# A change to a kernel

A Trainium2 kernel in raw Bass. Each change is traced through the code before it is run; then its result is given, and at the end why.

## The inputs

From the reference program:

~~~python
D_MODEL = 2048
BATCH = 1
SEQ = 256
DEPTH = 2
CHUNK = 64
N_MIXERS = 3
NORM_EPS = 1e-6
NEG = -1e30
D_FF = -(-8 * D_MODEL // (3 * 256)) * 256
CONV_WIDTH = 31
MLA_HEADS = D_MODEL // 128
Q_LORA_RANK = 512
KV_LORA_RANK = 512
QK_NOPE_DIM = 128
QK_ROPE_DIM = 64
V_HEAD_DIM = 128
MLA_ROPE_THETA = 10000.0
Q_BLOCK = 128
SWA_HEAD_DIM = 64
SWA_HEADS = D_MODEL // SWA_HEAD_DIM
SWA_KV_HEADS = SWA_HEADS // 8
WINDOW = 128
WINDOW_CHUNKS = WINDOW // CHUNK
SWA_ROPE_THETA = 150000.0
N_CONV_LAYERS = len(range(0, DEPTH, N_MIXERS))
N_MLA_LAYERS = len(range(1, DEPTH, N_MIXERS))
N_SWA_LAYERS = len(range(2, DEPTH, N_MIXERS))
kernel_name = 'hybrid_chunk_causal_conv_mla_swa_encoder'
~~~

The reference program's inputs, by name, type and shape:

~~~text
x: float32 [1, 256, 2048]
positions: int32 [1, 256]
attn_norm_g: float32 [2, 2048]
ffn_norm_g: float32 [2, 2048]
final_norm_g: float32 [2048]
conv_w_pw1: float32 [1, 2048, 4096]
conv_b_pw1: float32 [1, 4096]
conv_w_dw: float32 [1, 31, 2048]
conv_b_dw: float32 [1, 2048]
conv_ln_g: float32 [1, 2048]
conv_ln_b: float32 [1, 2048]
conv_w_pw2: float32 [1, 2048, 2048]
conv_b_pw2: float32 [1, 2048]
mla_w_dq: float32 [1, 2048, 512]
mla_q_norm_g: float32 [1, 512]
mla_w_uq: float32 [1, 512, 3072]
mla_w_dkv: float32 [1, 2048, 576]
mla_kv_norm_g: float32 [1, 512]
mla_w_ukv: float32 [1, 512, 4096]
mla_w_o: float32 [1, 2048, 2048]
swa_w_qkv: float32 [0, 2048, 2560]
swa_b_qkv: float32 [0, 2560]
swa_sinks: float32 [0, 32]
swa_w_o: float32 [0, 2048, 2048]
swa_b_o: float32 [0, 2048]
ffn_w_gate: float32 [2, 2048, 5632]
ffn_w_up: float32 [2, 2048, 5632]
ffn_w_down: float32 [2, 5632, 2048]
~~~

## The kernel

This version passes the check below. Parts that the changes do not touch are left out, as marked.

~~~python
from contextlib import ExitStack
import numpy as np
import concourse.bass as bass
from concourse import mybir
from concourse.alu_op_type import AluOpType as ALU
F32 = mybir.dt.float32
F32R = mybir.dt.float32r
I32 = mybir.dt.int32
ACT = mybir.ActivationFunctionType
AX = mybir.AxisListType
P = 128
D = 2048
S = 256
TT = S // P
KT = D // P
DFF = 5632
CH = 512
GK = 4
KG = KT // GK
# ... lines 20 to 24 left out
CC = D // CH
# ... lines 26 to 32 left out
WHOLE = 2
# ... lines 34 to 39 left out
LT = LORA // P
QH = NOPE + ROPE
# ... lines 42 to 55 left out
Q1, Q3, Q5, D0, D1, Q6, D2, Q7, D3, Q2, G2, Q4, G3, U2, U3 = range(15)
# ... lines 57 to 87 left out
R_ATTN, R_FFN, R_LNG, R_LNB, R_BDW, R_QN, R_KVN = 0, 32, 64, 80, 96, 112, 116
R_ALL = 120
# ... lines 90 to 102 left out
def encoder(nc, x, positions, attn_norm_g, ffn_norm_g, final_norm_g, conv_w_pw1, conv_b_pw1, conv_w_dw,
# ... lines 104 to 106 left out
    with ctx:
        def sb(name, shape, dt=F32):
            return ctx.enter_context(nc.sbuf_tensor(name, shape, dt))
        def sem(name):
            return ctx.enter_context(nc.semaphore(name))
        resid = sb("resid", [P, TT, D])
        with nc.sbuf_tensor("s_hi", [P, 4, GK, P], F32R) as s_hi:
            with nc.sbuf_tensor("s_lo", [P, 4, GK, P], F32R) as s_lo:
                pass
        ytmp = sb("ytmp", [P, TT, D])
        x_hi = sb("x_hi", [P, KT, S], F32R)
        with nc.sbuf_tensor("x_f", [P, WHOLE * GK, S], F32) as x_f:
            pass
        x_lo = sb("x_lo", [P, KT, S], F32R)
        raw = sb("raw", [P, RING, GK * CH])
        w_hi = sb("w_hi", [P, RING, GK * CH], F32R)
        w_lo = sb("w_lo", [P, RING, GK * CH], F32R)
        with nc.sbuf_tensor("diag_last", [P, 2, PE_TAPS_LAST, P], F32) as diag_last:
# ... lines 125 to 128 left out
        scratch = sb("scratch", [P, 3584])
        ident = sb("ident", [P, P])
        tap_col = sb("tap_col", [P, TAPS, KT])
        vec_col = sb("vec_col", [P, R_ALL])
        bias1_col = sb("bias1_col", [P, 2 * KT])
# ... lines 134 to 141 left out
        rstd = sb("rstd", [P, 2])
        newton = sb("newton", [P, 2])
        bn = sb("bn", [P, TT, HALVES, 6])
        mv = sb("mv", [P, TT, 2])
        shift = sb("shift", [P, TT])
        nmax = sb("nmax", [P, 4])
        esum = sb("esum", [P, 4])
        erec = sb("erec", [P, 4])
        ps = ctx.enter_context(nc.psum_tensor("ps", [P, 8, 512], F32))
# ... lines 151 to 156 stand in the diff
        acc = scratch[:, o:o + CM * S].rearrange("p (m s) -> p m s", m=CM)
        glu_sig = scratch[:, o + CM * S:o + 2 * CM * S].rearrange("p (m s) -> p m s", m=CM)
        z_buf, z_sig, z_act = [scratch[:, 1024 * n:1024 * n + 1024].rearrange("p (b f) -> p b f", b=2)
                               for n in range(3)]
        ff_sig = scratch[:, 0:1024].rearrange("p (t f) -> p t f", t=TT)
        ff_h = scratch[:, 1024:2048].rearrange("p (t f) -> p t f", t=TT)
        x_sum = scratch[:, 0:2048].rearrange("p (k s) -> p k s", k=2 * GK)
        s_sum = ytmp[:, 1, :].rearrange("p (n k s) -> p n k s", n=4, k=GK)
        q1, q5, q167 = [scratch[:, 2048 + CH * n:2560 + CH * n] for n in range(3)]
        qT = scratch[:, 0:512].rearrange("p (a s) -> p a s", a=2)
        kT = scratch[:, 512:1024].rearrange("p (a s) -> p a s", a=2)
        v_sb = scratch[:, 1024:1536].rearrange("p (t f) -> p t f", t=TT)
        q_raw = scratch[:, 1536:1792]
        prob = scratch[:, 2048:2816].rearrange("p (a f) -> p a f", a=2)
        pT = scratch[:, 2816:3584].rearrange("p (a f) -> p a f", a=2)
        krT = ytmp[:, 1, 1024:1280]
        mask = ytmp[:, 1, 1280:1664]
        rope_a = ytmp[:, 0, 1024:1280]
        rope_b = ytmp[:, 0, 1280:1536]
        lat_junk = ytmp[:, 0, 1024:1536]
        swap = ytmp[:, 1, 1792:1920]
        twice = ytmp[0:ROPE, 0, 1536:1664]
        swap_twice = ytmp[0:ROPE, 0, 1664:1792]
        k_raw = ytmp[0:ROPE, 0, 1792:2048]
        rstd_rows = ytmp[:, 0, 1792:2048].rearrange("p (t c) -> p t c", t=TT)
        c_q = ytmp[:, :, 0:LORA]
        c_kv = ytmp[:, :, LORA:2 * LORA]
        out_t = out[0].rearrange("(t p) d -> p t d", p=P)
        def hi32(ap):
            return ap.bitcast(F32)
        x_in = [sem(f"x_in{t}") for t in range(TT)]
# ... lines 188 to 199 left out
        consts = sem("consts")
        vec_t = sem("vec_t")
        vec_done = sem("vec_done")
        chain = sem("chain")
        turn_ready = sem("turn_ready")
        rope_ready = sem("rope_ready")
        sq_act = sem("sq_act")
        rstd_ready = sem("rstd_ready")
# ... lines 208 to 215 stand in the diff
        glu_done = sem("glu_done")
        conv_step = sem("conv_step")
        diag_done = sem("diag_done")
        row_done = sem("row_done")
        conv_tr = sem("conv_tr")
        prod_done = sem("prod_done")
        prod_added = sem("prod_added")
# ... lines 223 to 251 left out
        qr_zero = sem("qr_zero")
# ... lines 253 to 275 left out
        def wait_lo(eng, g, i=None, per=0):
            if KG <= g < G_ADDED:
                eng.wait_ge(lo_added[g % RING], 16 * (g // KG if g % KG >= WHOLE else 1))
# ... lines 279 to 317 left out
        def _(sp):
# ... lines 319 to 330 left out
            x_t = x[0].rearrange("(t p) d -> p t d", p=P)
            for t in range(TT):
                sp.dma_start(resid[:, t, :], x_t[:, t, :]).then_inc(x_in[t], 16)
            w1 = conv_w_pw1[0].rearrange("(k p) (h n) -> p k h n", p=P, h=2)
            def pw1_loads(s):
                for j in range(KG):
# ... lines 337 to 342 left out
                    dst = raw[:, slot, :].rearrange("p (k h n) -> p k h n", k=GK, h=2)
# ... lines 344 to 361 left out
            def ffn_loads(l):
# ... lines 363 to 375 left out
                for n, w in ((0, wg), (1, wu)):
                    for j in range(KG):
                        f_load(KG * n + j, tile_rows(w, slice(GK * j, GK * j + GK), slice(0, CH)))
# ... lines 379 to 396 left out
            for j in range(KG):
                load(tile_rows(mla_w_dq[0], slice(GK * j, GK * j + GK), slice(0, CH)), G_DQ + j)
            for j in range(KG):
                load(tile_rows(mla_w_dkv[0], slice(GK * j, GK * j + GK), slice(0, CH)), G_DKV + j)
            load(tile_rows(mla_w_dkv[0], slice(0, KT), slice(LORA, LORA + ROPE)), G_KR, cols=ROPE, tiles=KT)
            def pair_loads(g, h, i=None, per=0, step=0):
# ... lines 403 to 405 left out
                dst = raw[:, slot, 0:LT * 2 * QH].rearrange("p (k n) -> p k n", k=LT)
                for part, r0, r1 in ((slice(0, 2 * NOPE), 0, NOPE), (slice(2 * NOPE, 2 * QH), NOPE, QH)):
                    for a in range(2):
                        col = base * (2 * QH) + 2 * QH * h + QH * a + r0
                        n0 = part.start + (r1 - r0) * a
                        sp.dma_start(dst[:, :, n0:n0 + r1 - r0], tile_rows(mla_w_uq[0], slice(0, LT), bass.ds(col, r1 - r0))
# ... lines 412 to 421 left out
            for t in range(TT):
                sp.wait_ge(rows_dve, t + 1)
                sp.dma_start(out_t[:, t, D // 2:], ytmp[:, t, D // 2:]).then_inc(stored, 16)
            sp.wait_ge(stored, 16 * 2 * TT)
        @block.gpsimd
        def _(pool):
            pool.memset(ident[:, :], 0.0).then_inc(consts, 1)
            pool.wait_ge(consts, 1)
# ... lines 430 to 435 stand in the diff
                slot = g % RING
                pool.wait_ge(neg_done, split_no(g) - SPLIT + 1)
                pool.dma_start(hi32(w_lo[:, slot, :]), raw[:, slot, :], accum_op=ALU.add).then_inc(lo_added[slot], 16)
            def conv_sums(s):
                u = s % 2
                both = acc[:, 2 * u:2 * u + 2, :].rearrange("p m s -> p (m s)")
                for n in range(1, PROD_TAPS[s]):
# ... lines 443 to 450 left out
            for s in range(HALVES):
                if s == HALVES - 1:
                    for j in range(WHOLE):
                        conv_low(G_PW2 + j)
                    conv_low(G_PW2 + WHOLE)
                else:
                    conv_low(G_PW1 + KG * (s + 1) + WHOLE)
# ... lines 458 to 469 left out
            pool.wait_ge(rstd_ready, RSTD[3])
            pool.wait_ge(prod_added, PROD_ADD[HALVES])
            half = ROPE // 2
            eye = ident[:, :].rearrange("p (h r) -> p h r", h=2)
            swap2 = swap.rearrange("p (h r) -> p h r", h=2)
            pool.tensor_scalar(swap2[:, :, 0:half], eye[:, :, half:ROPE], -1.0, None, ALU.mult).then_inc(swaps, 1)
            pool.tensor_copy(swap2[:, :, half:ROPE], eye[:, :, 0:half]).then_inc(swaps, 1)
            pool.wait_ge(swaps, 2)
            for n in range(2):
                pool.tensor_copy(twice[:, ROPE * n:ROPE * n + ROPE], ident[0:ROPE, 0:ROPE]).then_inc(swaps, 1)
# ... lines 480 to 486 left out
            for idx, (n, t) in enumerate(FINAL):
                pool.wait_ge(out_added, ADDED[5] + TT * CC * (FC - 1) + idx + 1)
                pool.tensor_tensor(ytmp[:, t, CH * n:CH * n + CH], resid[:, t, CH * n:CH * n + CH],
                                   row_bc[:, CH * n:CH * n + CH], ALU.mult).then_inc(scaled_g, 1)
        @block.scalar
        def _(act):
            for n, (dst, src) in enumerate(small_inputs()):
                act.dma_start(dst, src).then_inc(vec_in if n < VECS else small_in, 16)
            act.wait_ge(consts, 2)
            act.activation(esum[:, 0:1], ident[:, 0:1], ACT.Square).then_inc(warm, 1)
            act.wait_ge(warm, 1)
            def hi(g, i=None, per=0):
                slot = g % RING
                act.wait_ge(raw_in[slot], val(LANDED * (g // RING + 1), i, LANDED * per // RING))
                if G_DQ <= g < G_DQ + RING:
                    wait_f_used(act, 0, F_LAST + g - G_DQ)
                elif g >= KG and not in_float32(g - RING):
                    act.wait_ge(group_used, val(g - RING + 1, i, per))
                act.activation(w_hi[:, slot, :], raw[:, slot, :], ACT.Copy).then_inc(hi_done, 1)
            def hi_and_negative(g):
# ... lines 507 to 525 stand in the diff
                    if kk % 2 == 0:
                        act.wait_ge(x_tr, XT[norm] + k // 2 + 1)
                    act.activation(x_hi[:, k, :], ps[:, TBANK[norm][n] + kk // 2, S * (kk % 2):S * (kk % 2) + S],
                                   ACT.Copy, scale=vec_col[:, gain + k:gain + k + 1]).then_inc(xhi_done, 1)
            def norm(norm, gain, done=0):
                for n in range(done, CC):
# ... lines 532 to 541 stand in the diff
                for w in range(PE_TAPS_LAST):
                    act.activation(diag_last[:, mm, w, :], ident[:, :], ACT.Copy,
                                   scale=tap_col[:, w, KT - 2 + mm:KT - 1 + mm]).then_inc(diag_done, 1)
            def gate_sigmoid(s):
                u = s % 2
                act.wait_ge(group_used, G_PW1 + KG * s + KG)
                if s >= 2:
                    act.wait_ge(glu_done, 2 * (s - 1))
                for mm in range(2):
                    col = KT + 2 * s + mm
                    act.activation(glu_sig[:, 2 * u + mm, :], ps[:, 2 * u + 1, S * mm:S * mm + S], ACT.Sigmoid,
                                   bias=bias1_col[:, col:col + 1]).then_inc(glu_sig_done, 1)
            def products(s, n0, n1):
                u = s % 2
                for n in range(n0, min(n1, PROD_TAPS[s])):
# ... lines 557 to 563 left out
                    for mm in range(2):
                        m, tile = 2 * u + mm, 2 * s + mm
                        act.wait_ge(glu_done, tile + 1)
                        dst = acc[:, m, :] if n == 0 else prod_slot(s, n)[:, S * mm:S * mm + S]
                        act.activation(dst, vbuf[:, m, w:w + S], ACT.Copy, scale=tap_col[:, w, tile:tile + 1]
                                       ).then_inc(prod_done, 1)
            def rows_out(s):
                for t in range(TT):
# ... lines 572 to 574 left out
                    act.activation(ytmp[:, t, CH // 2 * s:CH // 2 * (s + 1)], ps[:, conv_bank(s) + t, 0:CH // 2],
                                   ACT.Copy).then_inc(row_done, 1)
# ... lines 577 to 589 left out
            act.wait_ge(rstd_ready, 2)
            for c in range(CC):
                if c == CC - 1:
                    act.wait_ge(row_done, TT * HALVES)
                act.activation(ytmp[:, 0, CH * c:CH * c + CH], ytmp[:, 0, CH * c:CH * c + CH], ACT.Identity,
                               bias=shift[:, 0:1], scale=rstd[:, 0:1]).then_inc(y_act, 1)
            def gain_and_sigmoid(b):
                act.wait_ge(x_tr, XT[1] + b + 1)
                if b >= 2:
                    act.wait_ge(z_act_done, b - 1)
                for kk in range(2):
                    k = 2 * b + kk
                    act.activation(z_buf[:, b % 2, S * kk:S * kk + S], ps[:, b, S * kk:S * kk + S], ACT.Identity,
                                   bias=vec_col[:, R_LNB + k:R_LNB + k + 1],
                                   scale=vec_col[:, R_LNG + k:R_LNG + k + 1]).then_inc(z_done, 1)
# ... lines 605 to 607 left out
            for b in range(KT // 2):
# ... lines 609 to 611 left out
                act.activation(x_hi[:, 2 * b:2 * b + 2, :].rearrange("p k s -> p (k s)"), z_act[:, b % 2, :],
                               ACT.Copy).then_inc(xhi_done, 2)
            def f_hi(l, q):
# ... lines 615 to 621 left out
                act.activation(f_w_tile(w_hi, l, q), f_raw_tile(l, q), ACT.Copy).then_inc(f_hi_done, 1)
# ... lines 623 to 627 left out
            act.wait_ge(xlo_done, norm_counts(1) + KT)
            act.dma_start(pos_i.bitcast(I32), positions[0:1, :].to_broadcast([P, S])).then_inc(pos_in, 16)
            square(0)
            def ffn(l):
                def gate_sig(c):
                    for t in range(TT):
# ... lines 634 to 637 left out
                        act.activation(ff_sig[:, t, :], ps[:, t, :], ACT.Sigmoid,
                                       scale=rstd[:, t:t + 1]).then_inc(ff_sig_done, 1)
                def hidden(c):
                    for b in range(2):
                        act.wait_ge(ff_tr, 2 * (FC * l + c) + b + 1)
                        act.activation(a_hi[:, 0, 2 * b:2 * b + 2, :].rearrange("p k s -> p (k s)"), ps[:, 4 + b, :],
                                       ACT.Copy).then_inc(ahi_done, 1)
# ... lines 645 to 649 left out
                act.wait_ge(rstd_ready, RSTD[(2, 5)[l]])
                act.wait_ge(s_sum_done, l + 1)
                act.activation(s_hi[:, :, :, :].rearrange("p n k s -> p (n k s)"), ytmp[:, 1, :],
                               ACT.Copy).then_inc(s_hi_done, 1)
                gate_sig(0)
                parts_hi(1, Q1, Q3, Q5)
                for c in range(1, FC):
                    parts_hi(c, D0, D1)
                    wait_f_used(act, l, f_pos(c, Q1))
                    act.activation(q1, ps[:, 0, :], ACT.Copy).then_inc(q1_done, 1)
                    hidden(c - 1)
                    wait_f_used(act, l, f_pos(c, Q5))
                    act.activation(q5, ps[:, 3, :], ACT.Copy).then_inc(q5_done, 1)
                    parts_hi(c, Q6, D2, Q7, D3, Q2, G2)
                    wait_f_used(act, l, f_pos(c, Q7))
                    act.activation(q167, ps[:, 1, :], ACT.Copy).then_inc(q167_done, 1)
# ... lines 666 to 687 left out
            def latent(which, bank):
                dst = c_q if which == 0 else c_kv
                act.wait_ge(rstd_ready, RSTD[3])
                act.activation(dst[:, 0, :], ps[:, bank, :], ACT.Square, scale=rstd[:, 0:1],
                               accum_out=stat[:, 0:1]).then_inc(sq_act, 1)
                act.wait_ge(rstd_ready, 5 + which)
                act.activation(dst[:, 0, :], ps[:, bank, :], ACT.Copy, scale=rcomb[:, 0:1]).then_inc(y_act, 1)
            def latent_hi(which, bank, gain):
                for k in range(LT):
                    if k % 2 == 0:
                        act.wait_ge(lat_tr, 2 * which + k // 2 + 1)
                    act.activation(a_hi[:, which, k, :], ps[:, bank + k // 2, S * (k % 2):S * (k % 2) + S], ACT.Copy,
                                   scale=vec_col[:, gain + k:gain + k + 1]).then_inc(ahi_done, 1)
# ... lines 701 to 712 left out
            def pair_project(g, h, i=None):
                hi(g + 3, i, 4)
                act.wait_ge(group_used, val(g + 1, i, 4))
                act.activation(qT.rearrange("p a s -> p (a s)"), ps[:, 0, :], ACT.Copy).then_inc(qk_done, 1)
                hi(g + 4, i, 4)
                act.wait_ge(group_used, val(g + 2, i, 4))
                act.activation(kT.rearrange("p a s -> p (a s)"), ps[:, 2, :], ACT.Copy).then_inc(qk_done, 1)
            def pair_out(h, i=None):
                for a in range(2):
                    act.wait_ge(prob_tr, val(2 * h + a + 1, i, 4))
                    act.activation(pT[:, a, :], ps[:, 6 + a, 0:3 * P], ACT.Copy).then_inc(pT_done, 1)
                for a in range(2):
                    act.wait_ge(pv_done, val(2 * h + a + 1, i, 4))
                    dst = x_hi[:, 2 * h + a, :] if i is None else \
                        x_hi[:, bass.ds(i * 4 + 2 * h + a, 1), :].rearrange("p k s -> p (k s)")
                    act.activation(dst, ps[:, 6 + a, 0:S], ACT.Copy).then_inc(xhi_done, 1)
# ... lines 729 to 750 left out
            for idx, (n, t) in enumerate(FINAL):
                act.wait_ge(out_added, ADDED[5] + TT * CC * (FC - 1) + idx + 1)
                act.wait_ge(sq_act, SQ[5] + idx)
                act.activation(ff_sig[:, t, :], resid[:, t, CH * n:CH * n + CH], ACT.Square,
                               accum_out=ssq[:, t, n:n + 1]).then_inc(sq_act, 1)
                if (n, t) in TILE_END:
                    act.wait_ge(scaled_g, idx + 1)
                    act.wait_ge(rstd_ready, RSTD[6] + t)
                    act.activation(ytmp[:, t, 0:D // 2], ytmp[:, t, 0:D // 2], ACT.Copy,
                                   scale=rstd[:, t:t + 1]).then_inc(rows_act, 1)
                    act.wait_ge(rows_act, t + 1)
                    act.dma_start(out_t[:, t, 0:D // 2], ytmp[:, t, 0:D // 2]).then_inc(stored, 16)
        @block.vector
        def _(dve):
# ... lines 765 to 769 left out
            def lo(g, i=None, per=0):
                dve.wait_ge(hi_done, val(split_no(g) + 1, i, per))
                dve.tensor_tensor(w_lo[:, g % RING, :], raw[:, g % RING, :], hi32(w_hi[:, g % RING, :]),
                                  ALU.subtract).then_inc(lo_dve, 1)
            def f_lo(l, q):
                dve.wait_ge(f_hi_done, F_ALL * l + q + 1)
                dve.tensor_tensor(f_w_tile(w_lo, l, q), f_raw_tile(l, q), hi32(f_w_tile(w_hi, l, q)),
                                  ALU.subtract).then_inc(f_lo_done, 1)
            def inv_sqrt(root=rstd, c=slice(0, TT)):
                link(dve.tensor_scalar(newton[:, c].bitcast(I32), stat[:, c].bitcast(I32), 1, None, ALU.logical_shift_right))
                link(dve.tensor_scalar(root[:, c].bitcast(I32), newton[:, c].bitcast(I32), -1.0, float(0x5F3759DF),
                                       ALU.mult, ALU.add))
                for step in range(3):
                    link(dve.scalar_tensor_tensor(newton[:, c], root[:, c], -0.5, root[:, c], ALU.mult, ALU.mult))
                    link(dve.tensor_tensor(newton[:, c], newton[:, c], stat[:, c], ALU.mult))
                    last = dve.scalar_tensor_tensor(root[:, c], newton[:, c], 1.5, root[:, c], ALU.add, ALU.mult)
# ... lines 786 to 788 left out
            def mean_square(n, width):
                dve.wait_ge(sq_act, n)
                link(dve.tensor_scalar(stat[:, :], stat[:, :], 1.0 / width, EPS, ALU.mult, ALU.add))
            def chunk_lo(norm, n, gain):
                for kk in range(GK):
                    k = GK * n + kk
                    if kk % 2 == 0:
                        dve.wait_ge(xhi_done, norm_counts(norm) + k + 2)
                    dve.scalar_tensor_tensor(x_lo[:, k, :], ps[:, TBANK[norm][n] + kk // 2, S * (kk % 2):S * (kk % 2) + S],
                                             vec_col[:, gain + k:gain + k + 1], hi32(x_hi[:, k, :]),
                                             ALU.mult, ALU.subtract).then_inc(xlo_done, 1)
            def square_sum(norm):
                link(dve.tensor_tensor_reduce(out=ytmp[:, 1, :], in0=resid[:, 1, :], in1=resid[:, 1, :], scale=1.0,
                                              scalar=0.0, op0=ALU.mult, op1=ALU.add, accum_out=stat[:, 1:2]))
                mean_square(SQ[norm], D)
                inv_sqrt().then_inc(rstd_ready, 1)
# ... lines 805 to 825 stand in the diff
                dve.wait_ge(vec_done, 3)
            def norm(norm, gain, done=0):
                for n in range(done, CC):
                    chunk_lo(norm, n, gain)
                dve.wait_ge(out_added, ADDED[norm])
                square_sum(norm)
# ... lines 832 to 839 stand in the diff
            def conv_half(s):
                u = s % 2
                dve.wait_ge(group_used, G_PW1 + KG * s + KG)
                for mm in range(2):
                    m, tile = 2 * u + mm, 2 * s + mm
                    dve.wait_ge(glu_sig_done, tile + 1)
                    dve.scalar_tensor_tensor(vbuf[:, m, HALO:], ps[:, 2 * u, S * mm:S * mm + S],
                                             bias1_col[:, tile:tile + 1], glu_sig[:, m, :],
                                             ALU.add, ALU.mult).then_inc(glu_done, 1)
                w0 = dve_tap0(s)
                bank = [ps[:, 6 + u, S * mm:S * mm + S] for mm in range(2)]
                for w in range(w0, TAPS):
                    for mm in range(2):
                        m, tile = 2 * u + mm, 2 * s + mm
                        if w == w0:
                            dve.wait_ge(glu_done, tile + 1)
                            dve.tensor_scalar(bank[mm], vbuf[:, m, w:w + S], tap_col[:, w, tile:tile + 1],
                                              vec_col[:, R_BDW + tile:R_BDW + tile + 1],
                                              ALU.mult, ALU.add).then_inc(conv_step, 1)
                            continue
                        dve.wait_ge(conv_step, DVE_STEP[s] + 2 * (w - w0) + mm - 1)
                        dve.scalar_tensor_tensor(bank[mm], vbuf[:, m, w:w + S], tap_col[:, w, tile:tile + 1],
                                                 bank[mm], ALU.mult, ALU.add).then_inc(conv_step, 1)
# ... lines 863 to 869 left out
            def row_stats(s):
                for t in range(TT):
                    if s < HALVES - 1:
                        dve.wait_ge(row_done, TT * s + t + 1)
                        src = ytmp[:, t, CH // 2 * s:CH // 2 * (s + 1)]
                    else:
                        dve.wait_ge(conv_tr, TT * s + t + 1)
                        src = ps[:, conv_bank(s) + t, 0:CH // 2]
# ... lines 878 to 888 left out
            dve.scalar_tensor_tensor(shift[:, :], mv[:, :, 0], -1.0, rstd[:, :], ALU.mult, ALU.mult).then_inc(rstd_ready, 1)
            for c in range(CC):
                if c == CC - 1:
                    dve.wait_ge(row_done, TT * HALVES)
                dve.tensor_scalar(ytmp[:, 1, CH * c:CH * c + CH], ytmp[:, 1, CH * c:CH * c + CH], mv[:, 1, 0:1],
                                  rstd[:, 1:2], ALU.subtract, ALU.mult).then_inc(y_dve, 1)
            def silu(b):
                dve.wait_ge(z_sig_done, b + 1)
                if b >= 2:
                    dve.wait_ge(xlo_done, norm_counts(1) + 2 * b - 2)
                dve.tensor_tensor(z_act[:, b % 2, :], z_buf[:, b % 2, :], z_sig[:, b % 2, :],
                                  ALU.mult).then_inc(z_act_done, 1)
            silu(0)
            for b in range(KT // 2):
                if b < KT // 2 - 1:
                    silu(b + 1)
                dve.wait_ge(xhi_done, norm_counts(1) + 2 * b + 2)
                dve.tensor_tensor(x_lo[:, 2 * b:2 * b + 2, :].rearrange("p k s -> p (k s)"), z_act[:, b % 2, :],
                                  hi32(x_hi[:, 2 * b:2 * b + 2, :]).rearrange("p k s -> p (k s)"),
                                  ALU.subtract).then_inc(xlo_done, 2)
            def rope_angle():
                dve.wait_ge(xlo_done, norm_counts(1) + KT)
# ... lines 911 to 923 left out
            def rope_reduced(quarter, dst, n):
# ... lines 925 to 929 left out
                dve.tensor_scalar(dst[:, :], frac, 3.1415925, -3.1415925, ALU.min, ALU.max).then_inc(turn_ready, 1)
# ... lines 931 to 972 left out
            def final_rows_and_norm():
                for idx, (n, t) in enumerate(FINAL):
# ... lines 975 to 978 left out
                    if (n, t) in TILE_END:
                        dve.wait_ge(sq_act, SQ[5] + idx + 1)
                        link(dve.tensor_reduce(stat[:, t:t + 1], ssq[:, t, :], AX.X, ALU.add))
                        link(dve.tensor_scalar(stat[:, t:t + 1], stat[:, t:t + 1], 1.0 / D, EPS, ALU.mult, ALU.add))
                        inv_sqrt(c=slice(t, t + 1)).then_inc(rstd_ready, 1)
                        dve.wait_ge(rstd_ready, RSTD[6] + t)
                        dve.wait_ge(scaled_g, idx + 1)
                        dve.tensor_scalar(ytmp[:, t, D // 2:], ytmp[:, t, D // 2:], rstd[:, t:t + 1], None,
                                          ALU.mult).then_inc(rows_dve, 1)
            def ffn(l):
                def hidden(c):
                    for b in range(2):
                        dve.wait_ge(ahi_done, AHI[l] + 2 * c + b + 1)
                        dve.tensor_tensor(a_lo[:, 0, 2 * b:2 * b + 2, :].rearrange("p k s -> p (k s)"), ps[:, 4 + b, :],
                                          hi32(a_hi[:, 0, 2 * b:2 * b + 2, :]).rearrange("p k s -> p (k s)"),
                                          ALU.subtract).then_inc(alo_done, 1)
                def gate_mul(c):
                    for t in range(TT):
                        dve.wait_ge(ff_sig_done, 2 * (FC * l + c) + t + 1)
                        dve.scalar_tensor_tensor(ff_h[:, t, :], ps[:, t, :], rstd[:, t:t + 1], ff_sig[:, t, :],
                                                 ALU.mult, ALU.mult).then_inc(ff_h_done, 1)
                def up_mul(c):
                    for t in range(TT):
# ... lines 1002 to 1006 left out
                        dve.scalar_tensor_tensor(ff_h[:, t, :], ps[:, 2 + t, :], rstd[:, t:t + 1], ff_h[:, t, :],
                                                 ALU.mult, ALU.mult).then_inc(ff_h_done, 1)
# ... lines 1009 to 1014 left out
                def x_sums():
# ... lines 1016 to 1018 left out
                    dve.wait_ge(xlo_done, norm_counts((2, 5)[l]) + 2 * GK)
# ... lines 1020 to 1024 left out
                def x_sums_lo():
                    dve.wait_ge(s_hi_done, l + 1)
                    dve.tensor_tensor(s_lo[:, :, :, :].rearrange("p n k s -> p (n k s)"), ytmp[:, 1, :],
                                      hi32(s_hi[:, :, :, :]).rearrange("p n k s -> p (n k s)"),
                                      ALU.subtract).then_inc(s_done, 1)
                def mix_q1_q6(c):
# ... lines 1031 to 1036 left out
                    dve.tensor_tensor(q5, q5, ps[:, 1, :], ALU.subtract).then_inc(mixed, 1)
                    dve.wait_ge(mixed, 4 * n + 2)
                    dve.tensor_tensor(ps[:, 2, :], ps[:, 2, :], q5, ALU.add).then_inc(mixed, 1)
                def mix_q7(c):
                    dve.wait_ge(q167_done, chunk_no(l, c) + 1)
                    dve.tensor_tensor(ps[:, 3, :], ps[:, 3, :], q167, ALU.subtract).then_inc(mixed, 1)
# ... lines 1043 to 1091 left out
            def latent(which, bank):
                dst = c_q if which == 0 else c_kv
# ... lines 1094 to 1098 left out
                dve.tensor_tensor(rcomb[:, :], rlat[:, :], rstd[:, :], ALU.mult).then_inc(rstd_ready, 1)
                dve.tensor_scalar(dst[:, 1, :], dst[:, 1, :], rlat[:, 1:2], None, ALU.mult).then_inc(y_dve, 1)
            def latent_lo(which, bank, gain):
                for k in range(LT):
                    if k % 2 == 0:
                        dve.wait_ge(ahi_done, 2 * FC + LT * which + k + 2)
                    dve.scalar_tensor_tensor(a_lo[:, which, k, :], ps[:, bank + k // 2, S * (k % 2):S * (k % 2) + S],
                                             vec_col[:, gain + k:gain + k + 1], hi32(a_hi[:, which, k, :]),
                                             ALU.mult, ALU.subtract).then_inc(alo_done, 1)
            dve.wait_ge(rstd_ready, RSTD[3])
# ... lines 1109 to 1120 left out
            dve.tensor_tensor(k_raw, ps[0:ROPE, 4, 0:S], rope_b[0:ROPE, :], ALU.mult).then_inc(kr_raw_done, 1)
# ... lines 1122 to 1129 left out
            def pair_raw(g, h, i=None):
# ... lines 1131 to 1133 left out
                dve.tensor_tensor(rope_a, q_raw, cosT[:, :], ALU.mult).then_inc(q_raw_done, 1)
# ... lines 1135 to 1139 left out
            def pair_out(h, i=None):
                for a in range(2):
                    dve.wait_ge(xhi_done, val(norm_counts(4) + 2 * h + a + 1, i, 4))
                    dst, high = (x_lo[:, 2 * h + a, :], x_hi[:, 2 * h + a, :]) if i is None else \
                        (x_lo[:, bass.ds(i * 4 + 2 * h + a, 1), :].rearrange("p k s -> p (k s)"),
                         x_hi[:, bass.ds(i * 4 + 2 * h + a, 1), :].rearrange("p k s -> p (k s)"))
                    dve.tensor_tensor(dst, ps[:, 6 + a, 0:S], hi32(high), ALU.subtract).then_inc(xlo_done, 1)
# ... lines 1147 to 1149 left out
            def pair_queries(h, i=None):
                dve.wait_ge(qr_swapped, val(h + 1, i, 2))
                dve.tensor_tensor(rope_b, ps[:, 1, S:2 * S], sinT[:, :], ALU.mult).then_inc(q_raw_done, 1)
# ... lines 1153 to 1156 left out
            def pair_softmax(h, i=None):
                for a in range(2):
                    dve.wait_ge(scored, val(2 * h + a + 1, i, 4))
                    dve.scalar_tensor_tensor(prob[:, a, :], ps[:, 4 + a, 0:3 * P], SM_SCALE, mask,
                                             ALU.mult, ALU.add).then_inc(prob_done, 1)
# ... lines 1162 to 1168 left out
                for a in range(2):
                    for q, (lo_, hi_) in enumerate(((0, P), (P, 3 * P))):
                        dve.tensor_scalar(prob[:, a, lo_:hi_], prob[:, a, lo_:hi_], erec[:, 2 * a + q:2 * a + q + 1],
                                          None, ALU.mult).then_inc(prob_done, 1)
# ... lines 1173 to 1194 left out
            norm(5, R_FFN + KT)
            ffn(1)
        @block.tensor
        def _(pe):
            def w_rows(tensor, slot, cols=CH):
                return tensor[:, slot, 0:(GK * CH // cols) * cols].rearrange("p (k n) -> p k n", n=cols)
            def product(dst, pairs, first, last, skip=False):
                for n, (lhsT, rhs) in enumerate(pairs):
                    ins = pe.matmul(dst, lhsT, rhs, start=first and n == 0, stop=last and n == len(pairs) - 1,
# ... lines 1204 to 1207 left out
            def token_group(g, i, per, j, dst, xh, xl, kt0, n_groups, x_count=None):
                wait_lo(pe, g, i, per)
                slot = g % RING
                wh, wl = w_rows(w_hi, slot), w_rows(w_lo, slot)
                for kk in range(GK):
                    if x_count is not None and kk % 2 == 0:
                        pe.wait_ge(xlo_done, x_count + kt0 + kk + 2)
                    for t in range(TT):
                        k = kt0 + kk
                        ins = product(dst[t],
# ... lines 1218 to 1235 stand in the diff
                    for kk in range(2):
                        for t in range(TT):
                            k = GK * n + 2 * b + kk
# ... lines 1239 to 1246 stand in the diff
                pe.transpose(ps[:, 6, 0:2 * KT], bias1_row, ident[0:2 * KT, 0:2 * KT])
                for q in range(4):
# ... lines 1249 to 1255 stand in the diff
                    if j == 1 and s >= 2:
                        conv_rows(s - 2)
                    g = G_PW1 + KG * s + j
                    if j < WHOLE:
                        pe.wait_ge(raw_in[g % RING], LANDED * (g // RING + 1))
                        w = w_rows(raw, g % RING)
                    else:
# ... lines 1263 to 1270 stand in the diff
                            bias_and_taps()
                    if s >= 2 and j == 0:
                        pe.wait_ge(glu_done, 2 * (s - 1))
                    for kk in range(GK):
                        k = GK * j + kk
                        for m in range(CM):
                            cols = slice(P * m, P * m + P)
                            if j < WHOLE:
                                pairs = [(w[:, kk, cols], x_f[:, k, :])]
                            else:
                                pairs = [(wh[:, kk, cols], x_hi[:, k, :]), (wh[:, kk, cols], x_lo[:, k, :]),
                                         (wl[:, kk, cols], x_hi[:, k, :])]
                            ins = product(ps[:, 2 * u + m // 2, S * (m % 2):S * (m % 2) + S], pairs,
                                          k == 0 and m % 2 == 0, k == KT - 1, skip=True)
                    ins.then_inc(group_used, 1)
            def conv_rows(s):
# ... lines 1287 to 1290 left out
                for t in range(TT):
                    for mm in range(2):
                        ins = pe.transpose(ps[:, conv_bank(s) + t, P * mm:P * mm + P], acc[:, 2 * u + mm, P * t:P * t + P],
                                           ident[:, :])
                    ins.then_inc(conv_tr, 1)
            def conv_rows_last():
# ... lines 1297 to 1306 left out
                for t in range(TT):
                    for mm in range(2):
                        ins = product(ps[:, conv_bank(s) + t, P * mm:P * mm + P],
                                      [(acc[:, 2 + mm, P * t:P * t + P], ident[:, :])], False, True, skip=True)
                    ins.then_inc(conv_tr, 1)
            for s in range(HALVES):
                channel_half(s)
# ... lines 1314 to 1320 stand in the diff
                        between()
                    token_group(g0 + j, None, 0, j, [ps[:, t, :] for t in range(TT)], x_hi, x_lo, GK * j, KG,
                                x_count=x_count)
                with pe.Fori(0, CC - 1) as i:
                    dst = [ps[:, bass.ds(i * TT + TT + t, 1), :].rearrange("p b n -> p (b n)") for t in range(TT)]
                    for j in range(KG):
                        token_group(g0 + KG + j, i, KG, j, dst, x_hi, x_lo, GK * j, KG)
            square(G_PW2, norm_counts(1))
            def ffn(l, x_count, added):
                def three_of(q, dst, lhs, first, last):
                    wh, wl = w_rows(w_hi, ring_slot(l, f_w(q))), w_rows(w_lo, ring_slot(l, f_w(q)))
                    for kk in range(GK):
                        ah, al = lhs(kk)
                        ins = product(ps[:, dst, :], three(ah, al, wh[:, kk, :], wl[:, kk, :]), first and kk == 0,
                                      last and kk == GK - 1, skip=True)
                    return ins
                def x_tile(j, t):
                    toks = slice(P * t, P * t + P)
                    return lambda kk: (x_hi[:, GK * j + kk, toks], x_lo[:, GK * j + kk, toks])
                def s_tile(n):
                    return lambda kk: (s_hi[:, n - 1, kk, :], s_lo[:, n - 1, kk, :])
                def first_half(part):
                    for j in range(KG):
# ... lines 1344 to 1346 left out
                        if part == 0:
                            pe.wait_ge(xlo_done, x_count + GK * (j + 1))
# ... lines 1349 to 1356 left out
                def strassen(c, p, dst, lhs, first=False):
                    wait_f_lo(pe, l, f_pos(c, p))
                    three_of(f_pos(c, p), dst, lhs, first, False).then_inc(f_used, 1)
# ... lines 1360 to 1366 left out
                def hidden(c):
                    pe.wait_ge(ff_h_done, 4 * (FC * l + c) + 4)
                    for b in range(2):
                        pe.wait_ge(out_added, added + TT * CC * (c - 1) + 5 + b)
                        for kk in range(2):
                            for t in range(TT):
                                m = 2 * b + kk
                                ins = pe.transpose(ps[:, 4 + b, S * kk + P * t:S * kk + P * t + P],
                                                   ff_h[:, t, P * m:P * m + P], ident[:, :])
# ... lines 1376 to 1435 left out
                def between(n):
                    if n == 3:
                        pe.wait_ge(xlo_done, norm_counts(3) + GK)
# ... lines 1439 to 1452 left out
            pe.wait_ge(xlo_done, norm_counts(3) + 2 * GK)
            for j in range(KG):
                if j == 1:
                    residual_transposes(3, 3, ADDED[3] - TT * CC)
                pe.wait_ge(xlo_done, norm_counts(3) + GK * (j + 1))
                token_group(G_DQ + j, None, 0, j, [ps[:, t, :] for t in range(TT)], x_hi, x_lo, GK * j, KG)
            for j in range(KG):
                token_group(G_DKV + j, None, 0, j, [ps[:, 2 + t, :] for t in range(TT)], x_hi, x_lo, GK * j, KG)
            def latent_transposes(src, bank):
                for b in range(2):
                    for kk in range(2):
                        for t in range(TT):
                            k = 2 * b + kk
# ... lines 1466 to 1473 stand in the diff
                ins = pe.matmul(ps[:, 7, P * t:P * t + P], rstd_rows[:, t, :], ident[:, :], start=True, stop=True)
            ins.then_inc(kr_twice, 1)
            wait_lo(pe, G_KR)
            wh, wl = w_rows(w_hi, G_KR % RING, ROPE), w_rows(w_lo, G_KR % RING, ROPE)
            for k in range(KT):
# ... lines 1479 to 1486 stand in the diff
                    pe.wait_ge(alo_done, 2 * FC + LT)
                wait_lo(pe, g, i, 4)
                wh, wl = w_rows(w_hi, g % RING, 2 * QH), w_rows(w_lo, g % RING, 2 * QH)
                for a in range(2):
                    for k in range(LT):
                        cols = slice(NOPE * a, NOPE * a + NOPE)
                        product(ps[:, 0, S * a:S * a + S],
# ... lines 1494 to 1526 left out
            def pair_out(h, i=None):
                pe.wait_ge(prob_done, val(7 * h + 7, i, 14))
                for a in range(2):
                    if not (h == 0 and i is None):
                        base = norm_counts(4) + 2 * h - 2 + a + 1
                        pe.wait_ge(xlo_done, val(base, i, 4))
                    for s in range(3):
                        ins = pe.transpose(ps[:, 6 + a, P * s:P * s + P], prob[:, a, KEYS[s]], ident[:, :])
# ... lines 1535 to 1574 left out
XT = {0: 0, 1: KT // 2, 2: KT, 3: 3 * KT // 2, 5: 2 * KT}
# ... lines 1576 to 1600 left out
~~~

## The check

Each version is built for the chip and then run in the instruction-level simulator with its race detector on. The run must end, and the outputs must be finite and agree with the reference within bounds. A version can fail by a data race, a semaphore race, a deadlock, NaN or inf, wrong values, a read of memory that it has not written, or a refusal by the build. The simulator fills memory that was never written with NaN and refuses most reads of bytes that still belong to an earlier tile.

## Change 1, to the kernel above

~~~diff
--- before.py
+++ after.py
@@ -151,6 +151,10 @@
         vec_row = scratch[0:R_ALL, 1024:1024 + P]
         bias1_row = scratch[0:2 * KT, 1024 + P:1024 + 2 * P]
         tap_row = scratch[0:4 * TAPS, 1024 + 2 * P:1024 + 6 * P].rearrange("p (q c) -> p q c", q=4)
+        ones = scratch[:, 2688:2688 + P]
+        diag_r = scratch[:, 2816:2816 + S].rearrange("p (t c) -> p t c", t=TT)
+        rstd_bc = scratch[:, 3072:3072 + S]
+        x_t = ytmp[:, :, :].rearrange("p t d -> p (t d)")
         ang, a_top, a_low, frac, turns, whole, pos_f, pos_i = [scratch[:, S * n:S * n + S] for n in range(8)]
         vbuf = scratch[:, 0:CM * (S + HALO)].rearrange("p (m s) -> p m s", m=CM)
         o = CM * (S + HALO)
@@ -208,8 +212,12 @@
         y_act = sem("y_act")
         y_dve = sem("y_dve")
         x_tr = sem("x_tr")
-        xf_act = sem("xf_act")
-        xf_dve = sem("xf_dve")
+        ones_done = sem("ones_done")
+        diag_r_done = sem("diag_r_done")
+        bc_ready = sem("bc_ready")
+        bc_done = sem("bc_done")
+        xf_done = sem("xf_done")
+        xt_done = sem("xt_done")
         xhi_done = sem("xhi_done")
         xlo_done = sem("xlo_done")
         glu_sig_done = sem("glu_sig_done")
@@ -430,6 +438,7 @@
             pool.affine_select(out=ident[:, :], in_=ident[:, :], compare_op=ALU.not_equal, fill=1.0, base=0,
                                pattern=[[-1, P]], channel_multiplier=1).then_inc(consts, 1)
             pool.wait_ge(consts, 2)
+            pool.memset(ones, 1.0).then_inc(ones_done, 1)
             for a in range(2):
                 pool.memset(qr_pad[ROPE * (1 - a):ROPE * (2 - a), a, :], 0.0).then_inc(qr_zero, 1)
             def conv_low(g):
@@ -507,19 +516,9 @@
                 slot = g % RING
                 hi(g)
                 act.activation(w_lo[:, slot, :], raw[:, slot, :], ACT.Copy, scale=-1.0).then_inc(neg_done, 1)
-            def first_norm(gain):
+            def first_squares():
                 act.wait_ge(x_in[0], 16)
                 act.activation(ytmp[:, 0, :], resid[:, 0, :], ACT.Square, accum_out=stat[:, 0:1]).then_inc(sq_act, 1)
-                act.wait_ge(rstd_ready, 1)
-                for n in range(CC):
-                    act.activation(ytmp[:, 0, CH * n:CH * n + CH], resid[:, 0, CH * n:CH * n + CH], ACT.Copy,
-                                   scale=rstd[:, 0:1]).then_inc(y_act, 1)
-                act.wait_ge(vec_done, 1)
-                for b in range(0, WHOLE * GK // 2, 2):
-                    act.wait_ge(x_tr, b + 1)
-                    for k in (2 * b, 2 * b + 1):
-                        act.activation(x_f[:, k, :], ps[:, b, S * (k % 2):S * (k % 2) + S], ACT.Copy,
-                                       scale=vec_col[:, gain + k:gain + k + 1]).then_inc(xf_act, 1)
             def chunk_hi(norm, n, gain):
                 for kk in range(GK):
                     k = GK * n + kk
@@ -532,10 +531,13 @@
                     chunk_hi(norm, n, gain)
                 act.wait_ge(out_added, ADDED[norm])
                 act.activation(ytmp[:, 0, :], resid[:, 0, :], ACT.Square, accum_out=stat[:, 0:1]).then_inc(sq_act, 1)
-            first_norm(R_ATTN)
+            first_squares()
             for j in range(WHOLE, KG):
-                chunk_hi(0, j, R_ATTN)
                 hi(G_PW1 + j)
+                for k in range(GK * j, GK * j + GK, 2):
+                    act.wait_ge(xt_done, k + 2 - WHOLE * GK)
+                    act.activation(x_hi[:, k:k + 2, :].rearrange("p k s -> p (k s)"), x_t[:, S * k:S * k + 2 * S],
+                                   ACT.Copy).then_inc(xhi_done, 2)
             act.dma_start(row_bc[:, :], conv_b_pw2[0:1, :].to_broadcast([P, D])).then_inc(bias2_in, 16)
             act.wait_ge(vec_done, 3)
             for mm in range(2):
@@ -805,21 +807,31 @@
             def first_norm(gain):
                 square_sum(0)
                 dve.wait_ge(rstd_ready, RSTD[0])
-                for n in range(CC):
-                    dve.tensor_scalar(ytmp[:, 1, CH * n:CH * n + CH], resid[:, 1, CH * n:CH * n + CH], rstd[:, 1:2],
-                                      None, ALU.mult).then_inc(y_dve, 1)
+                dve.wait_ge(consts, 2)
+                for t in range(TT):
+                    dve.tensor_scalar(diag_r[:, t, :], ident[:, :], rstd[:, t:t + 1], None, ALU.mult).then_inc(diag_r_done, 1)
                 dve.wait_ge(vec_t, 1)
                 dve.tensor_copy(vec_col[:, :], ps[:, 7, 0:R_ALL]).then_inc(vec_done, 1)
+                dve.wait_ge(bc_ready, 1)
+                dve.tensor_copy(rstd_bc, ps[:, 7, S:2 * S]).then_inc(bc_done, 1)
                 dve.wait_ge(vec_done, 1)
-                for b in range(1, WHOLE * GK // 2, 2):
-                    dve.wait_ge(x_tr, b + 1)
-                    for k in (2 * b, 2 * b + 1):
-                        dve.tensor_scalar(x_f[:, k, :], ps[:, b, S * (k % 2):S * (k % 2) + S],
-                                          vec_col[:, gain + k:gain + k + 1], None, ALU.mult).then_inc(xf_dve, 1)
+                dve.wait_ge(bc_done, 1)
+                def scaled(k, dst):
+                    dve.wait_ge(x_tr, k // 2 + 1)
+                    return dve.scalar_tensor_tensor(dst, ps[:, k // 2, S * (k % 2):S * (k % 2) + S],
+                                                    vec_col[:, gain + k:gain + k + 1], rstd_bc, ALU.mult, ALU.mult)
+                for k in range(WHOLE * GK):
+                    scaled(k, x_f[:, k, :]).then_inc(xf_done, 1)
+                dve.wait_ge(sq_act, 1)
                 for j in range(WHOLE, KG):
-                    chunk_lo(0, j, gain)
-                for j in range(WHOLE, KG):
+                    for k in range(GK * j, GK * j + GK):
+                        scaled(k, x_t[:, S * k:S * k + S]).then_inc(xt_done, 1)
                     lo(G_PW1 + j)
+                    for k in range(GK * j, GK * j + GK, 2):
+                        dve.wait_ge(xhi_done, k + 2 - WHOLE * GK)
+                        dve.tensor_tensor(x_lo[:, k:k + 2, :].rearrange("p k s -> p (k s)"), x_t[:, S * k:S * k + 2 * S],
+                                          hi32(x_hi[:, k:k + 2, :]).rearrange("p k s -> p (k s)"),
+                                          ALU.subtract).then_inc(xlo_done, 2)
                 dve.wait_ge(vec_t, 2)
                 dve.tensor_copy(bias1_col[:, :], ps[:, 6, 0:2 * KT]).then_inc(vec_done, 1)
                 dve.tensor_copy(tap_col[:, :, :].rearrange("p w t -> p (w t)"), ps[:, 7, 0:TAPS * KT]).then_inc(vec_done, 1)
@@ -832,8 +844,7 @@
             dve.wait_ge(x_in[1], 16)
             first_norm(R_ATTN)
             dve.wait_ge(bias2_in, 16)
-            dve.wait_ge(y_act, CC)
-            dve.wait_ge(y_dve, CC)
+            dve.wait_ge(x_tr, XT[1])
             for t in range(TT):
                 dve.tensor_tensor(resid[:, t, :], resid[:, t, :], row_bc[:, :], ALU.add).then_inc(out_added, 1)
             dve.memset(vbuf[:, :, 0:HALO], 0.0).then_inc(conv_step, 1)
@@ -1218,18 +1229,23 @@
                                       three(xh[:, k, P * t:P * t + P], xl[:, k, P * t:P * t + P], wh[:, kk, :], wl[:, kk, :]),
                                       j == 0 and kk == 0, j == n_groups - 1 and kk == GK - 1)
                 ins.then_inc(group_used, 1)
-            def transposes(n, y_count):
+            def transposes():
                 for b in range(KT // 2):
-                    if n == 0 and b == 7:
-                        pe.wait_ge(vec_done, 1)
                     if b % 2 == 0:
-                        pe.wait_ge(y_act, y_count + b // 2 + 1)
-                        pe.wait_ge(y_dve, y_count + b // 2 + 1)
+                        pe.wait_ge(y_act, b // 2 + 1)
+                        pe.wait_ge(y_dve, b // 2 + 1)
                     for kk in range(2):
                         for t in range(TT):
                             ins = pe.transpose(ps[:, b, S * kk + P * t:S * kk + P * t + P],
                                                ytmp[:, t, P * (2 * b + kk):P * (2 * b + kk) + P], ident[:, :])
                     ins.then_inc(x_tr, 1)
+            def first_transposes(b):
+                for t in range(TT):
+                    pe.wait_ge(x_in[t], 16)
+                    for kk in range(2):
+                        ins = pe.transpose(ps[:, b, S * kk + P * t:S * kk + P * t + P],
+                                           resid[:, t, P * (2 * b + kk):P * (2 * b + kk) + P], ident[:, :])
+                ins.then_inc(x_tr, 1)
             def residual_transposes(norm, n, added):
                 pe.wait_ge(out_added, added + TT * (n + 1))
                 for b in range(2):
@@ -1239,8 +1255,10 @@
                             ins = pe.transpose(ps[:, TBANK[norm][n] + b, S * kk + P * t:S * kk + P * t + P],
                                                resid[:, t, P * k:P * k + P], ident[:, :])
                     ins.then_inc(x_tr, 1)
+            pe.wait_ge(consts, 2)
+            for b in range(2):
+                first_transposes(b)
             pe.wait_ge(vec_in, 16 * VECS)
-            pe.wait_ge(consts, 2)
             pe.transpose(ps[:, 7, 0:R_ALL], vec_row, ident[0:R_ALL, 0:R_ALL]).then_inc(vec_t, 1)
             def bias_and_taps():
                 pe.wait_ge(small_in, 16 * SMALL)
@@ -1249,7 +1267,16 @@
                     ins = pe.transpose(ps[:, 7, 4 * TAPS * q:4 * TAPS * q + 4 * TAPS], tap_row[:, q, :],
                                        ident[0:4 * TAPS, 0:4 * TAPS])
                 ins.then_inc(vec_t, 1)
-            transposes(0, 0)
+            for b in range(2, KT // 2 - 1):
+                first_transposes(b)
+            pe.wait_ge(ones_done, 1)
+            for t in range(TT):
+                pe.wait_ge(diag_r_done, t + 1)
+                ins = pe.matmul(ps[:, 7, S + P * t:S + P * t + P], ones, diag_r[:, t, :], start=True, stop=True)
+            ins.then_inc(bc_ready, 1)
+            pe.wait_ge(vec_done, 1)
+            pe.wait_ge(bc_done, 1)
+            first_transposes(KT // 2 - 1)
             def channel_half(s):
                 u = s % 2
                 for j in range(KG):
@@ -1263,8 +1290,7 @@
                         wait_lo(pe, g)
                         wh, wl = w_rows(w_hi, g % RING), w_rows(w_lo, g % RING)
                     if s == 0 and j < WHOLE:
-                        pe.wait_ge(xf_act, GK // 2 * (j + 1))
-                        pe.wait_ge(xf_dve, GK // 2 * (j + 1))
+                        pe.wait_ge(xf_done, GK * (j + 1))
                     elif s == 0:
                         pe.wait_ge(xlo_done, GK * (j - WHOLE + 1))
                         if j == KG - 1:
@@ -1314,7 +1340,7 @@
             conv_rows(HALVES - 2)
             conv_rows_last()
             pe.wait_ge(row_done, TT * HALVES)
-            transposes(1, CC)
+            transposes()
             def square(g0, x_count, between=None):
                 for j in range(KG):
                     if between is not None and j == KG - 1:
@@ -1466,8 +1492,8 @@
                             ins = pe.transpose(ps[:, bank + b, S * kk + P * t:S * kk + P * t + P],
                                                src[:, t, P * k:P * k + P], ident[:, :])
                     ins.then_inc(lat_tr, 1)
-            pe.wait_ge(y_act, 2 * CC + 1)
-            pe.wait_ge(y_dve, 2 * CC + 1)
+            pe.wait_ge(y_act, CC + 1)
+            pe.wait_ge(y_dve, CC + 1)
             latent_transposes(c_q, 5)
             pe.wait_ge(kr_raw_done, 1)
             for t in range(TT):
@@ -1479,8 +1505,8 @@
                 ins = product(ps[0:ROPE, 4, 0:S], [(wh[:, k, :], x_hi[:, k, :]), (wh[:, k, :], x_lo[:, k, :]),
                                                    (wl[:, k, :], x_hi[:, k, :])], k == 0, k == KT - 1)
             ins.then_inc(group_used, 1)
-            pe.wait_ge(y_act, 2 * CC + 2)
-            pe.wait_ge(y_dve, 2 * CC + 2)
+            pe.wait_ge(y_act, CC + 2)
+            pe.wait_ge(y_dve, CC + 2)
             latent_transposes(c_kv, 2)
             def pair_project(g, h, i=None):
                 if h == 0 and i is None:
~~~

### Trace

1. Hunks in order.
- New views: `ones` scratch 2688:2816, `diag_r` 2816:3072, `rstd_bc` 3072:3328, `x_t` = `ytmp` flattened to 4096 columns.
- `xf_act` and `xf_dve` go; six new semaphores come.
- Pool: memset of `ones`.
- ACT: `first_norm` becomes `first_squares`; the `y_act` and `xf_act` increments go; `x_hi` is copied from `x_t`.
- DVE: writes `diag_r`, `rstd_bc`, `x_f`, `x_t`, `x_lo`; the bias add waits on `x_tr`.
- PE: transposes `resid` directly, a broadcast matmul goes into bank 7 columns 256:512, `xf_done` wait, `y_*` thresholds drop by CC.

2. Numbers. KT=16, KG=4, CC=4, WHOLE*GK=8, XT[1]=8. `x_t` for k=8..15 covers columns 2048:4096, exactly `ytmp[:, 1, :]`.

3. Counts. Before the change the first norm gave 4 `y_act` and 4 `y_dve` increments, and `transposes(1, CC)` waited for CC+b//2+1. Now the layer-norm loops give the first four, matching b//2+1. `latent` gives CC+1 and CC+2, matching the new waits. `xhi_done`: 2 per pair, 4 pairs, total 8, equal to the old two `chunk_hi` calls; `xlo_done` is 8 likewise. Waits ask for 2, 4, 6, 8, all reachable values. `x_tr` still gets 8 increments. Other `y_act`/`y_dve` waits in left-out lines cannot be seen.

4. Scratch overlap. `tap_row` ends at 1024+768=1792. `vbuf`: `m = 2*u+mm` and `m // 2` give CM=4; with HALO 30 it ends at 1144, `acc` at 2168, `glu_sig` at 3192. So `glu_sig` (2168:3192) overlaps `ones`, `diag_r` and part of `rstd_bc`. Can a sigmoid write land before the last read? `gate_sigmoid(0)` waits `group_used >= G_PW1+KG`; group 3 on PE waits `xlo_done >= 8`, which DVE increments only after `xhi_done >= 8`, after `xt_done >= 8`, the last `scaled` read of `rstd_bc`. The PE reads of `ones` and `diag_r` finish at `bc_ready`, earlier in that chain. `prod_slot` is left out; `products` waits on `glu_done`, later still.

5. Maths of the broadcast. out[m,n] = sum over k of ones[k,m]·diag_r[k,t,n] = rstd[n,t]. Column S+128t+n holds the rstd of token 128t+n, matching the transposed layout `S*kk + P*t`. `scaled` gives (x·gain)·rstd. Each matmul is a single group with `start=True`. The Trainium skill, "PSUM — Partial Sum Buffer", states that the first-matmul flag clears bits and not data, so the t=0 result survives t=1. Operands are fp32 SBUF, output fp32 PSUM, and `scaled` has one PSUM tensor input. `diag_r` is read after `diag_r_done`, `ones` after `ones_done`, `ident` on DVE after `consts >= 2`.

6. Bank 7, first use. PE writes `vec_row` transposed into 0:120 and increments `vec_t`. DVE order: `diag_r` t=0, t=1, then `dve.wait_ge(vec_t, 1)`, then `dve.tensor_copy(vec_col[:, :], ps[:, 7, 0:R_ALL])`. PE order: transposes b=2..6, `wait_ge(ones_done, 1)`, `wait_ge(diag_r_done, t + 1)`, `pe.matmul(ps[:, 7, S + P * t:...])`. Does anything order the matmul against the copy?

7. PE side of that pair. The waits before the matmuls are `x_in`, `vec_in`, `consts`, `ones_done`, `diag_r_done`. `diag_r_done` is incremented by instructions that precede the copy, so it says nothing about it. `pe.wait_ge(vec_done, 1)` stands after `ins.then_inc(bc_ready, 1)`.

8. DVE side. The copy waits only on `vec_t >= 1`; `dve.wait_ge(bc_ready, 1)` comes after the copy is issued. So `diag_r_done` reaching 2 releases the second matmul at the moment DVE reaches the copy, the next instruction in its queue. Columns are disjoint (0:120 against 256:512), but both span all 128 partitions of bank 7. The Trainium skill, "PSUM — Partial Sum Buffer", says a TensorE write and a VectorE read in one bank and quadrant collide even at different addresses, and that guarding must go by bank. The old code kept `pe.wait_ge(vec_done, 1)` before its next bank-7 write; the new matmuls come ahead of that wait. This is an unordered PE write and DVE read in one PSUM bank, with no edge on any schedule.

9. Later bank-7 uses. `first_transposes(7)` waits `vec_done >= 1` and `bc_done >= 1`, covering both copies. `bias_and_taps` writes banks 6 and 7 after `xlo_done >= 8`, which follows every `scaled` read of banks 4..7.

10. Banks 0 and 1 under `channel_half(0)`. Group 0 waits `xf_done >= 4`, reached when the reads for k=0..3 (banks 0, 1) are complete; DVE meanwhile reads banks 2..7. When `channel_half(1)` writes banks 2, 3, PE has passed `xf_done >= 8`. ACT no longer reads PSUM in this phase, so no ACT–DVE bank pair arises.

11. `x_t` write against the junk write of `square_sum(0)` to `ytmp[:, 1, :]`. That write is `link`ed, and the chain ends in `rstd_ready`, which DVE waits on before `diag_r`. ACT's junk write goes to `ytmp[:, 0, :]`, disjoint. ACT reads `x_t` after `xt_done`; DVE reads it after `xhi_done`, which follows `xt_done`. The later `rows_out` writes to `ytmp` follow PE work behind `xlo_done >= 8`, though their waits are left out.

12. Deadlock. ACT: `hi(2)`, then waits for `xt_done` 2 and 4. DVE: `scaled` k=8..11, `lo(2)` waits for `hi_done`, then for `xhi_done`. `hi(2)` needs only `raw_in`, since g < KG if G_PW1 is 0 (that constant is left out). k=14, 15 need `x_tr >= 8`, which needs `bc_done`, given before any `scaled`. PE's `diag_r_done` needs `rstd_ready`, which needs `sq_act` from ACT's first square. Every wait points backwards along the chain.

13. `resid` update. The PE reads finish at `x_tr >= 8`, which DVE waits on. ACT's square read is covered by `sq_act >= 1`. DVE's own read is covered by the link chain. PE's reads of `resid` follow `x_in[t]`.

14. Removed ACT waits. `rstd_ready >= 1` and `vec_done >= 1` go. ACT's next visible vector reads follow `act.wait_ge(vec_done, 3)`, and its later `rstd` reads follow `rstd_ready >= 2`. The `row_bc` DMA loses no wait of its own.

15. Weighing. Counts, values and deadlock checks close on quoted lines. One pair stays open: the broadcast matmuls into bank 7 and the `vec_col` copy out of bank 7, ordered in neither direction. It occurs at the start of the run, ahead of anything else found. The bytes are disjoint, so the forecast rests on bank-level conflict checking, which the check counts as a data race. The expected first failure is that PSUM bank conflict.

Verdict before the run: it fails with a data race (chance of passing: 17 in 100).

### Result

The version failed with a data race.

~~~text
RaceCondition: Serialization hazard (Pool instruction with Q7 core 4 writing SBUF partitions 64-79 then Pool instruction with Q7 core 0 writing SBUF partitions 64-79): the earlier instruction is Pool instruction #8 and engine Pool is only synchronized with Pool instructions through #7 when the current instruction issues; two Q7 cores both reading, or both writing, the same 16 SBUF partitions at the same time can corrupt data and hang the Pool engine (seen on trn2 hardware). Make the Pool engine wait for the earlier instruction's completion before it issues the current one.
Earlier instruction:
I-841 :  PL Memset wait:S[consts]>=2 out=[dt.float32@scratch_set+2688:[[3584, 128], [1, 128]]] mode=Const constant=1065353216  update:S[ones_done]++1
Current instruction:
I-842 :  PL Memset out=[dt.float32@qr_pad_set+32768:[[512, 64], [1, 256]]] mode=Const constant=0  update:S[qr_zero]++1
~~~

## Trying a fix

I-841 is the added `pool.memset(ones, 1.0)` over 128 partitions. I-842 is the a=0 pass of the `qr_pad` memset, over `ROPE * (1 - a):ROPE * (2 - a)`, partitions 64 to 127. Cores are counted from the operand's start partition, so core 4 writes 64-79 in I-841 and core 0 writes them in I-842. `pool.wait_ge(consts, 2)` precedes both and orders neither behind the other. Pool must wait for `ones_done` before the loop; waiting there also covers a=1. The two loop passes use disjoint partitions, so they need nothing. Step 8 found a separate missing edge: the broadcast matmuls write bank 7 while DVE may copy `vec_col` from it. `pe.wait_ge(vec_done, 1)` therefore moves ahead of them.

~~~diff
--- before.py
+++ after.py
@@ -440,4 +440,5 @@
             pool.wait_ge(consts, 2)
             pool.memset(ones, 1.0).then_inc(ones_done, 1)
+            pool.wait_ge(ones_done, 1)
             for a in range(2):
                 pool.memset(qr_pad[ROPE * (1 - a):ROPE * (2 - a), a, :], 0.0).then_inc(qr_zero, 1)
@@ -1270,4 +1271,5 @@
             for b in range(2, KT // 2 - 1):
                 first_transposes(b)
+            pe.wait_ge(vec_done, 1)
             pe.wait_ge(ones_done, 1)
             for t in range(TT):
@@ -1275,5 +1277,4 @@
                 ins = pe.matmul(ps[:, 7, S + P * t:S + P * t + P], ones, diag_r[:, t, :], start=True, stop=True)
             ins.then_inc(bc_ready, 1)
-            pe.wait_ge(vec_done, 1)
             pe.wait_ge(bc_done, 1)
             first_transposes(KT // 2 - 1)
~~~

The Pool wait names the memset's own completion, so the two core assignments cannot meet. PE gives `vec_t` before it waits for `vec_done`, and DVE copies `vec_col` before it waits for `bc_ready`, so the moved wait closes no cycle and orders the bank-7 read before the matmuls. No count changes and no space is added. The remaining risk is a fault in left-out lines, such as another scratch view or a stale `y_act` threshold; a pass is more likely than not. Chance of passing: 77 in 100.

The patched version passed the check.

The patched version passes the check but was not run on a chip. The Pool wait cures the fault reported: the `qr_pad` memsets start only after the `ones` memset ends, which gives up that overlap. The a=1 pass did not need it, since core k covers the same partitions there as in the `ones` memset. The moved `vec_done` wait gives up overlap between the matmuls and the `vec_col` copy. No run tested it alone, so its need is not proven by the check.

## Why change 1 failed

The rule that decides comes from the message: two Q7 cores must not both write, or both read, the same 16 partitions at once, and the tensors may differ. The Trainium skill, "GPSIMD Engine Reference", adds that consecutive Pool instructions are no barrier between cores. Before the change, `pool.wait_ge(consts, 2)` stood directly before the `qr_pad` memsets. Harm on a chip rests on the message, which reports corruption and hangs seen on trn2.

The trace in hindsight. The outcome was reached by a wrong cause. Steps 6 to 8 decided it on the bank 7 pair, which is unordered in the code but is not the pair reported. The trace checked the readers of `ones` and the scratch overlap, but not the next Pool instruction.

Step 15 is false in "One pair stays open": a second pair was open, the `ones` memset and the first `qr_pad` memset, and the run stopped there.

Step 4 inferred CM=4 and took HALO as 30, step 12 assumed `G_PW1` is 0, and step 11 relied on `link` and the `rows_out` waits, all left out. Step 3 also left some waits unseen, so step 15 overstates in "Counts, values and deadlock checks close on quoted lines". The patched version orders the bank 7 pair as well, so no run shows whether the check flags it.

To carry over. When a Pool compute instruction is inserted, compare the partition ranges of its operands with those of the Pool compute instructions around it that no completion wait separates from it. If both instructions write, or both read, ranges that overlap but start at different partitions, the later one needs a wait for the earlier one's completion, even when the tensors differ.
